# A change to a kernel

A Trainium2 kernel in raw Bass. Each change is traced through the code before it is run; then its result is given, and at the end why.

## The inputs

From the reference program:

~~~python
D_MODEL = 2048
BATCH = 1
SEQ = 256
DEPTH = 1
DEC_BATCH = 8
DEC_SEQ = 8
PAST_LEN = 2048
PAGE_SIZE = 128
MIX_WIDTH = D_MODEL // 2
RWKV_HEAD_DIM = 64
RWKV_HEADS = MIX_WIDTH // RWKV_HEAD_DIM
DECAY_RANK = 64
AAA_RANK = 64
GATE_RANK = 128
SGU_CHUNK = 128
SGU_GROUPS = 8
SGU_GROUP_DIM = MIX_WIDTH // SGU_GROUPS
XATTN_HEADS = 4
XATTN_HEAD_DIM = MIX_WIDTH // XATTN_HEADS
MEM_LEN = 256
N_BRANCH = 3
D_FF = 11 * D_MODEL // 4
CONV_WIDTH = 3
RMS_EPS = 1e-6
LN_EPS = 1e-5
GN_EPS = 64e-5
N_SHIFT = 3 * MIX_WIDTH + DECAY_RANK + AAA_RANK + GATE_RANK
N_IN = N_SHIFT + 2 * MIX_WIDTH + MIX_WIDTH + N_BRANCH * D_MODEL
kernel_name = 'rwkv7_sgu_memxattn_gated_hybrid_step'
_drawn_inputs = setup_inputs
def setup_inputs(seed: int = 0) -> dict:
    key = jax.random.key(seed)
    ks = iter(jax.random.split(key, 48))
    f32 = jnp.float32
    L, D, W, F2 = DEPTH, D_MODEL, MIX_WIDTH, 2 * D_FF
    nrm = lambda shape, s: jax.random.normal(next(ks), shape, f32) * s
    gain = lambda shape: 1.0 + nrm(shape, 0.05)
    return {
        'x_prompt': nrm((BATCH, SEQ, D), 1.0),
        'x_sample': nrm((DEC_BATCH, DEC_SEQ, D), 1.0),
        'mem_prompt': nrm((BATCH, MEM_LEN, D), 1.0),
        'state_wkv': nrm((L, DEC_BATCH, RWKV_HEADS, RWKV_HEAD_DIM, RWKV_HEAD_DIM), 0.3),
        'state_shift': nrm((L, DEC_BATCH, N_SHIFT), 1.0),
        'cache_mem_k': nrm((L, DEC_BATCH, MEM_LEN, XATTN_HEADS, XATTN_HEAD_DIM), 1.0),
        'cache_mem_v': nrm((L, DEC_BATCH, MEM_LEN, XATTN_HEADS, XATTN_HEAD_DIM), 1.0),
        'state_ffn_conv': nrm((L, DEC_BATCH, CONV_WIDTH - 1, F2), 1.0),
        'g_pre_mix': gain((L, D)),
        'w_in': nrm((L, D, N_IN), D ** -0.5),
        'mu_shift': jax.random.uniform(next(ks), (L, N_SHIFT), f32),
        'w0': jax.random.uniform(next(ks), (L, W), f32, -5.0, -0.5),
        'w_decay': nrm((L, DECAY_RANK, W), DECAY_RANK ** -0.5),
        'a0': nrm((L, W), 0.5),
        'w_aaa': nrm((L, AAA_RANK, W), AAA_RANK ** -0.5),
        'w_gate': nrm((L, GATE_RANK, W), GATE_RANK ** -0.5),
        'k_k': 0.85 + nrm((L, W), 0.05),
        'k_a': gain((L, W)),
        'r_k': nrm((L, RWKV_HEADS, RWKV_HEAD_DIM), 0.1),
        'lnx_w': gain((L, W)),
        'lnx_b': nrm((L, W), 0.02),
        'sgu_g': gain((L, W)),
        'sgu_b': nrm((L, W), 0.02),
        'w_s': nrm((L, SGU_GROUPS, SGU_CHUNK, SGU_CHUNK), SGU_CHUNK ** -0.5),
        'b_s': 1.0 + nrm((L, SGU_GROUPS, SGU_CHUNK), 0.1),
        'g_mem': gain((L, D)),
        'w_mem_k': nrm((L, D, W), D ** -0.5),
        'w_mem_v': nrm((L, D, W), D ** -0.5),
        'w_branch': nrm((L, N_BRANCH, W, D), W ** -0.5),
        'w_out': nrm((L, D, D), D ** -0.5),
        'g_post_mix': gain((L, D)),
        'g_pre_ffn': gain((L, D)),
        'w_up': nrm((L, D, F2), D ** -0.5),
        'conv_w': nrm((L, CONV_WIDTH, F2), CONV_WIDTH ** -0.5),
        'conv_b': nrm((L, F2), 0.02),
        'w_down': nrm((L, D_FF, D), D_FF ** -0.5),
        'g_post_ffn': gain((L, D)),
    }
def setup_inputs(seed=0):
    import zlib
    import numpy as np
    out = dict(_drawn_inputs(seed))
    spreads = {}
    factors = {'lnx_b': 6.371, 'sgu_b': 2.835, 'conv_b': 3.433}
    for name, (base, spread) in spreads.items():
        noise = np.random.default_rng([zlib.crc32(name.encode()), seed]).standard_normal(out[name].shape)
        drawn = base * np.exp(spread * noise) if base else spread * noise
        out[name] = __import__('jax').numpy.asarray(drawn.astype(out[name].dtype))
    for name, factor in factors.items():
        out[name] = (out[name] * factor).astype(out[name].dtype)
    return out
~~~

## The kernel

This version passes the check below. Parts that the changes do not touch are left out, as marked.

~~~python
from contextlib import ExitStack, contextmanager
import concourse.bass as bass
from concourse import mybir
F32 = mybir.dt.float32
F32R = mybir.dt.float32r
ALU = mybir.AluOpType
ACT = mybir.ActivationFunctionType
AX_X = mybir.AxisListType.X
ds = bass.ds
P = 128
D = 2048
KD = D // P
TP, NB, TB = 256, 8, 8
TS = NB * TB
T = TP + TS
# ... lines 16 to 37 left out
U_BR = [66, 90, 114]
# ... lines 39 to 48 left out
for _name, _n in PARAMS:
    COL[_name] = _at
    _at += _n // P
NPRM = _at
class Prog:
# ... lines 54 to 59 left out
    def do(self, ins, name=None):
        name = name or self.own
        ins.then_inc(self.sem(name), 1)
        self.n[name] = self.n.get(name, 0) + 1
        self.eng.wait_ge(self.sem(name), self.value(name))
    @contextmanager
    def loop(self, start, end, per):
        with self.eng.Fori(start, end) as i:
# ... lines 68 to 71 left out
            before = dict(self.n)
            yield i
            got = {m: self.n[m] - before.get(m, 0) for m in self.n if self.n[m] != before.get(m, 0)}
# ... lines 75 to 78 left out
def hybrid_step(nc, A, O):
    ctx = ExitStack()
    with ctx:
        sems = {}
        def S(name):
            if name not in sems:
                sems[name] = ctx.enter_context(nc.semaphore(name))
            return sems[name]
# ... lines 87 to 100 left out
        wk = sb("work", [P, 5120])
# ... lines 102 to 113 left out
        bank = [ctx.enter_context(nc.psum_tensor(f"bank{i}", [P, 512], F32)) for i in range(8)]
# ... lines 115 to 140 left out
        def lin(c, k, i):
            return c if not k else k * i + c
        def load_unit(sp, src, c, k=0, i=0):
            if c >= 2 or k:
                count = lin(c - 1, k, i)
                if k:
                    count = sp.to_reg(count)
                    sp.wait_ge(S("hi_done"), 1)
                sp.wait_ge(S("hi_done"), count)
                sp.wait_ge(S("lo_done"), count)
            sp.dma_start(raw[c % 2][:, :].rearrange("p (k n) -> p k n", n=src.shape[2]), src)\
              .then_inc(S(f"raw_loaded{c % 2}"), 16)
        def pe_left(eng, c, k, i, parts_k):
            if c >= NS or k:
                eng.wait_ge(S("parts"), lin(parts_of(c - NS), parts_k, i))
        def hi_unit(act, c, k=0, i=0, pk=None):
            if c >= U_END:
                return
# ... lines 159 to 168 stand in the diff
        def bank_free(pe, t, k=0, i=0):
            if t >= 4:
                pe.wait_ge(S(f"tile_out{t % 4}"), lin(t // 4, k // 4, i))
        def three(pe, out, a_hi, a_lo, b_hi, b_lo, first, last):
            pe.matmul(out, a_hi, b_hi, start=first, stop=False)
            pe.matmul(out, a_hi, b_lo, start=False, stop=False)
            return pe.matmul(out, a_lo, b_hi, start=False, stop=last)
        def pe_group_steps(pe, u, t, xh, xl, units, uk=0, tk=0, i=0, chunks=None):
            for h in range(units):
                pe.wait_ge(S("hi_done"), lin(u + h + 1, uk, i))
                s = (u + h) % NS
                for c in range(2):
                    if h == 0:
                        bank_free(pe, t + c, tk, i)
                    out = bank[(t + c) % 4][:, 0:T]
                    for k in range(8):
# ... lines 185 to 191 left out
                    if c == 0:
                        pe.wait_ge(S("lo_done"), lin(u + h + 1, uk, i))
# ... lines 194 to 203 left out
        def tile_ready(eng, u, pk=0, i=0, part=2):
            eng.wait_ge(S("parts"), lin(parts_of(u) if part == 2 else parts_of(u) - 2 + part, pk, i))
# ... lines 206 to 306 left out
        def mem_hi_part(act, aa, k):
            act.wait_ge(S("mem_g"), k + 1)
            aa.do(act.activation(ah[:, 2 * k:2 * k + 2, 0:MEM], memg(k), ACT.Copy), "mem_hi")
        def entry_act(act, aa):
            act.wait_ge(S("gm_ps"), 1)
            aa.do(act.activation(gm, bank[7][:, 496:512], ACT.Copy), "gm_ready")
# ... lines 313 to 329 left out
        def entry_dve(dve, vv):
# ... lines 331 to 335 left out
            lo_unit(dve, 0)
# ... lines 337 to 340 left out
            lo_unit(dve, 1)
# ... lines 342 to 370 left out
        def parameters_act(act, aa):
            act.wait_ge(S("entry_ps"), 10)
            aa.do(act.activation(prm[:, 0:512], bank[4][:, :], ACT.Copy))
            aa.do(act.activation(prm[:, 512:NPRM], bank[5][:, 0:NPRM - 512], ACT.Copy))
            aa.do(act.activation(zz[:, 1400:1608], bank[5][:, 128:336], ACT.Copy), "prm_ready")
# ... lines 376 to 385 left out
        def mem_pe(pe):
            for u in range(16):
# ... lines 388 to 398 left out
                for tt in range(2):
                    t = 2 * g + tt
                    if u % 4 == 0:
                        bank_free(pe, t)
                    if tt and u < 2:
                        mem_turned(pe, 2 + 4 * u)
                        mem_turned(pe, 3 + 4 * u)
                    if tt and u == 6:
                        parameters_pe(pe)
                    r = slice(128 * tt, 128 * tt + 128)
                    for k in range(4):
                        kk = 4 * (u % 4) + k
                        if u < 4 and tt == 0 and k % 2 == 0:
# ... lines 412 to 415 left out
                    if tt == 0:
                        pe.wait_ge(S("lo_done"), u + 1)
# ... lines 418 to 425 left out
        def xn_hi_part(act, aa, c):
            act.wait_ge(S("x_g"), 4 * c + 4)
            tile_ready(act, 12 + c)
            aa.do(act.activation(ah[:, 4 * c:4 * c + 4, :], mix[:, 4 * c:4 * c + 4, :], ACT.Copy), "xn_hi")
# ... lines 430 to 433 left out
        def mem_act(act, aa):
            for u in range(16):
# ... lines 436 to 452 left out
                if u % 4 == 3:
                    for t in range(2 * (u // 4), 2 * (u // 4) + 2):
# ... lines 455 to 459 left out
                        act.activation(mkv_stage[t % 4], bank[t % 4][:, :], ACT.Copy, scale=rs[:, t % 2:t % 2 + 1])\
# ... lines 461 to 469 left out
        def mem_dve(dve, vv):
# ... lines 471 to 473 left out
            for u in range(16):
# ... lines 475 to 479 left out
                lo_unit(dve, u + 2)
# ... lines 481 to 503 left out
        def mem_pool(pool):
            for t in range(8):
                pool.wait_ge(S(f"tile_out{t % 4}"), t // 4 + 1)
                g, tt = t // 2, t % 2
                dst = O["mem_k"] if g < 2 else O["mem_v"]
                pool.dma_start(dst[128 * tt:128 * tt + 128, 512 * (g % 2):512 * (g % 2) + 512], mkv_stage[t % 4])\
# ... lines 510 to 514 left out
        ATT_P = [(f"ps{n}", f"pp{n}", f"po{n}") for n in range(8)]
# ... lines 516 to 528 left out
        for n in range(8):
            ORDER_RW += ([f"ps{n + 1}"] if n < 7 else []) + [f"pp{n}", f"po{n}"]
        ORDER_RW += ["wz", "wq"]
        AT_STEP, _n = {}, 0
        for name in ORDER_RW:
            _n += STEPS_RW.get(name, 0)
            AT_STEP[name] = _n
        ALL_W = 8 * UNITS_W
        assert AT_STEP["kt0"] >= 66 and _n <= ALL_W, (AT_STEP, ALL_W)
        class Beside:
# ... lines 539 to 546 left out
            def before(self, name):
                self.due(AT_STEP[name])
        def beside_act(act):
            def unit(n):
                hi_unit(act, U_W + n + 2)
            def group(g):
                for c in range(2):
                    b = (T_W + 2 * g + c) % 4
                    tile_ready(act, U_W + 2 * g + 1, part=c + 1)
                    if g < 4:
                        act.activation(q[:, 2 * g + c, 0:T], bank[b][:, 0:T], ACT.Copy).then_inc(S(f"tile_out{b}"), 1)
# ... lines 558 to 561 left out
                    act.activation(rw[:, k, 0:TP], bank[b][:, 0:TP], ACT.Copy, scale=keep_mu[:, k:k + 1])
                    act.activation(s8[:, :, 1:TB], p8[:, :, 1:TB], ACT.Copy, scale=keep_mu[:, k:k + 1])
                    act.activation(last_t.rearrange("p (s k) -> p s k", s=NB + 1)[:, :, k],
                                   bank[b][:, TP - 1:T].rearrange("p (s t) -> p s t", t=1)[:, 0:65:8, 0], ACT.Copy)\
                       .then_inc(S("rw_part"), 1)
            return Beside(1, unit, group)
        def beside_dve(dve):
            def unit(n):
                lo_unit(dve, U_W + n + 2)
# ... lines 571 to 585 left out
        s0t = qr[:, 896:1408].rearrange("p (b v) -> p b v", b=NB)
# ... lines 587 to 593 left out
        v_, alp, be, ka, rh, t_x, t_ad, t_bd, t_bo, t_rt, t_bk, ka_t, t_ck, bon = [wslot(n) for n in range(2, 16)]
# ... lines 595 to 598 left out
        y_, ym, ysq = t_x, zc[:, 0:T], zc[:, T:2 * T]
        cum, ldx, pt = be, ka, t_bk
        rk = t_bo
        kkv, av = rw[:, 24, 0:T], rw[:, 25, 0:T]
        sq = qr[:, 2316:2636]
        wlr = qr[:, 640:896]
        pend_p, pend_s = qr[:, 2176:2180], qr[:, 2180:2188]
        sp_out = qr[0:64, 2188:2316]
        s_out = zz[0:64, 640:1664]
        s0raw = zz[64:128, 640:1664]
        RING = (4, 5, 7)
        PR = {}
        for _n in ["bonus", "ABt", "ABs", "beCt", "beCs", "A2", "B2", "BCt", "BCs", "RT1", "B4", "vkt", "vks", "RT2", "s0t",
                   "Q", "QT", "Z0", "Z0s", "Q2", "QT2", "XB", "Z1", "QT4", "alT", "Z2", "z", "za", "ssq", "Z3", "X4", "St", "Ss",
                   "S1", "X1", "S2", "S4", "S3", "X", "g", "mean", "trp", "var", "tr0", "tr1"]:
            PR[_n] = len(PR)
# ... lines 615 to 628 stand in the diff
            pool.dma_start(O["shift_s"][0:102, :], sh_stage[KSH:128, 0:128]).then_inc(S("shift_stored"), 16)
            pool.dma_start(O["shift_s"][102:208, :], sh_stage[0:106, 128:256]).then_inc(S("shift_stored"), 16)
        def wkv_pool(pool, pp):
            def load_low(j):
                n = slice(128 * j, 128 * j + 128)
                pool.dma_start(wlr[0:64, 0:128], A["w_decay"][:, n]).then_inc(S("pair_in"), 16)
                pool.dma_start(wlr[64:128, 0:128], A["w_aaa"][:, n]).then_inc(S("pair_in"), 16)
            def load_state(j):
                for h in range(2):
                    dst = s0raw.rearrange("v (b h k) -> v b h k", b=NB, h=2)[:, :, h, :]
                    pool.dma_start(dst, A["state_wkv"][:, 2 * j + h].rearrange("b v k -> v b k")).then_inc(S("pair_in"), 16)
            def load_gate(j):
                pool.dma_start(wlr[:, 128:256], A["w_gate"][:, 128 * j:128 * j + 128]).then_inc(S("gate_in"), 16)
            pool.wait_ge(S("at_v"), 3 * NB)
            load_state(0)
            pool.wait_ge(S("heads_lo"), 2)
            load_low(0)
            load_gate(0)
            pool.wait_ge(S("at_ps"), at_base(NB) + 24 - 3)
            pp.do(pool.memset(mixf, 0.0), "mix_zero")
            for j in range(KW):
                pool.wait_ge(S("wkv_ps"), PS0 + NPR * j + PR["bonus"] + 1)
                load_low(min(j + 1, KW - 1))
                pool.wait_ge(S("wkv_ps"), PS0 + NPR * j + PR["s0t"] + 1)
                load_state(min(j + 1, KW - 1))
# ... lines 654 to 659 stand in the diff
                    src = s_out.rearrange("v (b h k) -> v b h k", b=NB, h=2)[:, :, h, :]
                    pool.dma_start(O["wkv_s"][:, 2 * j + h].rearrange("b v k -> v b k"), src).then_inc(S("state_stored"), 16)
                pool.dma_start(O["wkv_p"][2 * j:2 * j + 2].rearrange("h v k -> v h k"),
                               sp_out.rearrange("v (h k) -> v h k", h=2)).then_inc(S("state_stored"), 16)
                if j + 1 < KW:
                    pool.wait_ge(S("wkv_ps"), PS0 + NPR * (j + 1))
                    load_gate(j + 1)
                if j == 3:
                    pool.wait_ge(S("parts"), parts_of(U_BR[1] - 1))
                    for n, dst in enumerate((bh, bl)):
                        pool.dma_start(dst[:, :, :].rearrange("p k t -> p (k t)"), A["sgu_parts"][n]).then_inc(S("sgu_back"), 16)
        def row_(tile):
            return rw[:, slice(tile, tile + 1) if isinstance(tile, int) else ds(tile, 1), 0:T].rearrange("p k t -> p (k t)")
        def prepare_kk(dve, vv, j):
            vv.do(dve.tensor_scalar(kkv, row_(j + 8), pcol("k_k", j), None, ALU.mult))
            vv.do(dve.tensor_tensor(sq, kkv, kkv, ALU.mult), "kk_sq")
# ... lines 676 to 679 left out
        def prepare_shifted(dve, vv, j):
            vv.do(dve.tensor_tensor(ldx, cum, ldx, ALU.subtract), "logs")
            vv.do(dve.tensor_scalar(av, av, 0.5, 0.5, ALU.mult, ALU.add))
        def prepare_k(dve, vv, j, first=False):
            tmp = t_bd if first else row_(j + 15)
            vv.do(dve.tensor_scalar(tmp, av, -1.0, pcol("k_a", j), ALU.add, ALU.mult))
            vv.do(dve.scalar_tensor_tensor(out=row_(j + 8), in0=tmp, scalar=1.0, in1=row_(j + 8), op0=ALU.add, op1=ALU.mult))
# ... lines 687 to 695 left out
        def prepare_ops(dve, vv, j):
            vv.do(dve.tensor_tensor(ka, row_(j + 8), cum, ALU.mult))
            vv.do(dve.tensor_tensor(be, av, cum, ALU.mult))
            vv.do(dve.tensor_tensor(rh, row_(j), pt, ALU.mult), "ops_ready")
        def prepare_rest(dve, vv, j):
            vv.do(dve.scalar_tensor_tensor(out=rk, in0=row_(j), scalar=pcol("r_k", j), in1=row_(j + 8), op0=ALU.mult,
                                           op1=ALU.mult), "rk_ready")
# ... lines 703 to 705 left out
        def wkv_start_dve(dve, vv, beside):
# ... lines 707 to 711 left out
            vv.do(dve.memset(st_[0], 0.0), "ring_out")
            vv.do(dve.memset(st_[1], 0.0), "gated_out")
            for c in range(2):
                vv.do(dve.memset(gs[:, c, :], 0.0), "gate_free")
            beside.before("wq")
            dve.wait_ge(S("wkv_ps"), 3)
            vv.do(dve.tensor_scalar(sq, pbank("ssq")[:, 0:T], 1e-24, None, ALU.max), "ring_out")
# ... lines 719 to 724 left out
            prepare_al(dve, vv, 0)
            beside.due(AT_STEP["wq"] + 20)
            prepare_ops(dve, vv, 0)
            prepare_rest(dve, vv, 0)
            beside.due(10 ** 6)
            for t in range(4):
                dve.wait_ge(S(f"tile_out{t}"), 14 if t >= 2 else 15)
            dve.wait_ge(S("mix_zero"), 1)
        STEPS = {"bonus": 8, "A2": 3, "RT1": 3, "RT2": 3, "Q": 3, "XB": 3, "alT": 4, "Z3": 4, "S1": 3, "S2": 3, "S3": 3,
                 "g": 5, "mean": 2, "var": 1}
        HELD = {"alT": 4, "g": 3}
        STEPS = {PR[_n]: v for _n, v in STEPS.items()}
        assert sum(STEPS.values()) == 48, sum(STEPS.values())
        UNIT_END = [next(p for p in range(NPR) if sum(STEPS.get(x, 0) for x in range(p + 1)) >= 8 * (j + 1)) for j in range(6)]
        def wkv_dve(dve, vv, n):
# ... lines 740 to 746 stand in the diff
                    dve.wait_ge(S("wkv_ps"), PS0 + NPR * i + PR[name] + 1)
                def tt(o, a, b, op, sem=None):
                    vv.do(dve.tensor_tensor(o, a, b, op), sem)
                def plain(o, name, n=T):
                    ps(name)
                    vv.do(dve.tensor_copy(o[:, 0:n], pbank(name)[:, 0:n]), "ring_out")
                def plus(o, name, n=T):
                    ps(name)
                    tt(o[:, 0:n], o[:, 0:n], pbank(name)[:, 0:n], ALU.add, "ring_out")
                def c3(ap):
                    return ap.rearrange("p (c t) -> p c t", t=CH)
                def part(o, name, at, chunks, m, sem=None):
# ... lines 759 to 766 stand in the diff
                    part(t_ad, name, 0, cs, m_ad)
                    part(t_bd, name, k, cs, m_bd)
                    part(t_bo, name, k, states, m_bo, "ring_out")
                for name, cs in (("beCt", TURNED), ("beCs", UPRIGHT)):
                    k = 64 * len(cs)
                    ps(name)
                    vv.do(dve.tensor_copy(zc3[:, cs[0]:cs[-1] + 1, 0:64], c3(pbank(name)[:, 0:k])))
                    tt(zc3[:, cs[0]:cs[-1] + 1, 64:128], c3(pbank(name)[:, k:2 * k]), m_in[:, cs[0]:cs[-1] + 1, :], ALU.mult, "ring_out")
                tt(c5(t_rt), c5(t_ad), bmid(m_id[:, :], NC), ALU.add)
                plain(t_a2, "A2")
                plain(t_b2, "B2")
                for name, cs in (("BCt", TURNED), ("BCs", UPRIGHT)):
                    ps(name)
                    part(t_bk, name, 0, cs, m_st)
                    part(t_ck, name, 64 * len(cs), cs, m_in, "ring_out")
                weights_low(0)
# ... lines 783 to 788 stand in the diff
                plain(zc, "Z0", 512)
                ps("Z0s")
                vv.do(dve.tensor_copy(zc[:, 512:640], pbank("Z0s")[:, 0:128]), "ring_out")
                weights_low(1)
                plain(t_ad, "Q2", TP)
                plain(t_bd, "QT2", TP)
                plain(t_x, "XB")
                plus(zc, "Z1", 512)
                plain(t_rt, "QT4", TP)
                plus(zc, "Z2", 512)
                weights_low(2)
                ps("ssq")
                vv.do(dve.tensor_scalar(sq, pbank("ssq")[:, 0:T], 1e-24, None, ALU.max), "ring_out")
                plus(zc, "Z3", 512)
                ps("X4")
                tt(t_x[:, TP:T], t_x[:, TP:T], pbank("X4")[:, 0:64], ALU.add, "ring_out")
                prepare_logs(dve, vv, i + 1)
                ps("St")
                tt(c3(st_all[:, 0:128]), c3(pbank("St")[:, 0:128]), bc(pend_p[:, 0:2], CH), ALU.mult)
                tt(step_[:, 0:64], pbank("St")[:, 128:192], m_id[:, :], ALU.add, "ring_out")
                ps("Ss")
                tt(c3(st_all[:, 128:256]), c3(pbank("Ss")[:, 0:128]), bc(pend_p[:, 2:4], CH), ALU.mult)
                tt(c3(step_[:, 64:192]), c3(pbank("Ss")[:, 128:256]), bmid(m_id[:, :], 2), ALU.add, "ring_out")
                prepare_shifted(dve, vv, i + 1)
                dve.wait_ge(S("turned_out"), OUT0_A + N_OUT_A * i + OUT_A["s0t"] + 1)
                tt(sam, bmid(t_x[:, TP:T], NB), bc(m_e8[:, :], HD), ALU.mult)
                tt(vtm, bmid(v_t[:, TP:T], NB), bc(m_e8[:, :], HD), ALU.mult, "sam_ready")
                def state(c):
                    ps(f"S{c}")
                    vv.do(dve.scalar_tensor_tensor(out=st_[c], in0=pbank(f"S{c}")[:, 0:64], scalar=pend_p[:, c:c + 1],
                                                   in1=st_[c], op0=ALU.mult, op1=ALU.add), "ring_out")
                state(1)
                ps("X1")
                tt(t_x[:, 64:128], t_x[:, 64:128], pbank("X1")[:, 0:64], ALU.add, "ring_out")
# ... lines 823 to 829 stand in the diff
                state(3)
                ps("X")
# ... lines 832 to 838 stand in the diff
                prepare_rest(dve, vv, i + 1)
                branch(1, 0)
                ps("g")
                vv.do(dve.scalar_tensor_tensor(out=bon, in0=bon, scalar=pcol("lnx_b", i), in1=bank[6][:, 0:T],
                                               op0=ALU.add, op1=ALU.mult))
                ps("mean")
                vv.do(dve.scalar_tensor_tensor(out=ym, in0=pbank("mean")[:, 0:T], scalar=-1.0 / HD, in1=y_,
                                               op0=ALU.mult, op1=ALU.add), "ring_out")
                tt(ysq, ym, ym, ALU.mult, "ym_sq")
                ps("trp")
                dve.wait_ge(S("state_free"), i + 1)
                vv.do(dve.tensor_copy(sp_out, pbank("trp")[0:64, 0:128]), "ring_out")
                vv.do(dve.scalar_tensor_tensor(out=ym, in0=ym, scalar=pcol("lnx_w", i), in1=bank[6][:, 0:T],
                                               op0=ALU.mult, op1=ALU.mult))
                ps("var")
                vv.do(dve.tensor_scalar(ysq, pbank("var")[:, 0:T], 1.0 / HD, GN_EPS, ALU.mult, ALU.add), "ring_out")
                prepare_ops(dve, vv, i + 1)
                branch(1, 1)
                dve.wait_ge(S("gn_sqrt"), i + 1)
# ... lines 858 to 867 stand in the diff
            aa.do(act.activation(sh_stage[:, 0:128], bank[4][:, 0:128], ACT.Copy), "shift_stage")
            aa.do(act.activation(sh_stage[0:106, 128:256], bank[4][0:106, 128:256], ACT.Copy), "shift_stage")
        def prepare_act(act, aa, j, ps=None, beside=None):
            if beside:
# ... lines 872 to 877 stand in the diff
                    aa.do(act.activation(v_t[:, c:c + k], o[:, 0:k], ACT.Copy))
                    aa.do(act.activation(ka_t[:, c:c + k], o[:, k:2 * k], ACT.Copy), "turned_out")
                for name, dst, n in (("s0t", qr[:, 896:1408], 512), ("alT", alp_t, 192)):
                    ps(name)
                    aa.do(act.activation(dst[:, 0:n], pbank(name)[:, 0:n], ACT.Copy), "turned_out")
                ps("z")
            else:
                act.wait_ge(S("wkv_ps"), 1)
            aa.do(act.activation(ldx, pbank("z")[:, 0:T], ACT.Tanh, scale=0.5,
                                 bias=half_b[:, ds(j, 1) if ps else slice(0, 1)]), "low_out")
            if ps:
                ps("za")
            else:
                act.wait_ge(S("wkv_ps"), 2)
            aa.do(act.activation(av, pbank("za")[:, 0:T], ACT.Tanh, scale=0.5,
                                 bias=half_b[:, ds(j + 8, 1) if ps else slice(8, 9)]), "low_out")
            act.wait_ge(S("logs"), j + 1)
# ... lines 895 to 899 left out
            if ps:
                act.wait_ge(S("ring_out"), OUT0 + N_OUT * (j - 1) + OUT["ssq"] + 1)
            else:
                act.wait_ge(S("ring_out"), 2)
# ... lines 904 to 906 left out
            if ps:
                ps("mean")
                act.wait_ge(S("ring_out"), OUT0 + N_OUT * j)
                aa.do(act.activation(ysq, ysq, ACT.Sqrt), "gn_sqrt")
                for m in range(2):
                    ps(f"tr{m}")
                    aa.do(act.activation(s_out[:, 512 * m:512 * m + 512], pbank(f"tr{m}")[0:64, :], ACT.Copy), "turned_out")
            else:
                aa.do(act.activation(v_, row_(j + 16), ACT.Copy), "turned_out")
            act.wait_ge(S("ops_ready"), j + 1)
            aa.do(act.activation(v_, row_(j + 16), ACT.Copy), "v_copied")
        def wkv_act(act, aa, n):
            with aa.loop(4 * n, 4 * n + 4, {"act": 2, "low_out": 2, "exps": 3, "kk_root": 1, "v_copied": 1, "gn_sqrt": 1, "turned_out": N_OUT_A}) as i:
# ... lines 920 to 924 left out
                def ps(name):
                    stream(PR[name])
                    act.wait_ge(S("wkv_ps"), PS0 + NPR * i + PR[name] + 1)
                prepare_act(act, aa, i + 1, ps)
# ... lines 929 to 932 left out
        def wkv_start_pe(pe, steps):
# ... lines 934 to 939 left out
            for h, name in enumerate(("z", "za")):
                r = slice(64 * h, 64 * h + 64)
                pe.matmul(pbank(name)[:, 0:T], wlr[r, 0:128], wa_in[r, :], start=True, stop=True).then_inc(S("wkv_ps"), 1)
            products(STEPS_RW["wq"])
            pe.wait_ge(S("kk_sq"), 1)
            pe.matmul(pbank("ssq")[:, 0:T], blk[:, :], sq, start=True, stop=True).then_inc(S("wkv_ps"), 1)
            products(ALL_W)
            pe.wait_ge(S("low_out"), 2)
        def wkv_pe(pe, n):
            u, t = U_BR[n], T_BR[n]
            for i in range(4 * n, 4 * n + 4):
# ... lines 951 to 953 left out
                        cu, ct = u - 24 * n + 3 * g, t - 32 * n + 4 * g
                        yield from pe_group_steps(pe, cu, ct, ah, al_, 2, 6, 8, i)
                        if n == 0:
                            pe.wait_ge(S("heads_lo"), 4)
                        else:
                            pe.wait_ge(S("sgu_back"), 32)
                        yield from pe_group_steps(pe, cu + 2, ct + 2, bh, bl, 1, 6, 8, i)
                steps = stream()
                def wait(name, value):
                    pe.wait_ge(S(name), value)
                def begin(name, *needs, ahead=0):
                    p = PR[name]
                    assert p == done[0] + ahead, name
                    for _ in range(STEPS.get(p, 0) - HELD.get(name, 0)):
                        next(steps, None)
                    if p < 3:
# ... lines 970 to 978 stand in the diff
                        else:
                            need.append(before)
                    by_dve, by_act = [OUT[m] for m in need if m in OUT], [OUT_A[m] for m in need if m in OUT_A]
                    if by_dve:
                        wait("ring_out", OUT0 + N_OUT * i + 1 + max(by_dve))
                    if by_act:
                        wait("turned_out", OUT0_A + N_OUT_A * i + 1 + max(by_act))
                    return pbank(name)
                def end(ins):
                    ins.then_inc(S("wkv_ps"), 1)
                    done[0] += 1
                def heads(out, pairs, start=True, stop=True, **kw):
                    for m, (a, b) in enumerate(pairs):
                        for h in range(2):
                            r = slice(64 * h, 64 * h + 64)
# ... lines 994 to 1013 left out
                def both(turned, upright, a1, b1, a2, b2):
                    t, s = begin(turned), begin(upright, ahead=1)
                    if turned == "ABt":
                        wait("ops_ready", i + 1)
# ... lines 1018 to 1040 left out
                o = begin("bonus")
                wait("rk_ready", i + 1)
                end(pe.matmul(o[:, 0:T], blk[:, :], rk, start=True, stop=True))
                both("ABt", "ABs", alp, be, be, alp)
                both("beCt", "beCs", be, None, be, rh)
# ... lines 1046 to 1050 left out
                o_t, o = begin("vkt"), begin("vks", ahead=1)
# ... lines 1052 to 1064 left out
                o = begin("s0t")
# ... lines 1066 to 1077 left out
                o = begin("alT")
                into_chunk(ch(o, 1), ch(alp, 2), m_id, 2)
                into_chunk(ch(o, 2), ch(alp, 3), m_id, 3).then_inc(S("al_upright"), 1)
                for _ in range(HELD["alT"]):
# ... lines 1082 to 1091 left out
                wait("kk_sq", i + 2)
                end(pe.matmul(o[:, 0:T], blk[:, :], sq, start=True, stop=True))
                apply("Z3", t_rt, range(NCK), "Z2")
                o = begin("X4", "s0t")
                end(heads(o[:, 0:64], [(alm[:, b, :], s0t[:, b, :]) for b in range(NB)]))
                o_t, o = begin("St", "Z3"), begin("Ss", ahead=1)
                wait("turned_out", OUT0_A + N_OUT_A * i + 1 + OUT_A["alT"])
# ... lines 1099 to 1127 left out
                wait("gated_out", i + 1)
# ... lines 1129 to 1142 left out
                wait("ring_out", OUT0 + N_OUT * i + 1 + OUT["X"])
# ... lines 1144 to 1148 left out
                for b in range(NB):
                    w = slice(TP + 8 * b, TP + 8 * b + 8)
                    last = heads(bank[6][:, w], [(s0t[:, b, :], rh[:, w])], start=False, stop=b == NB - 1, skip_group_check=True)
# ... lines 1152 to 1202 left out
        def guv_dve(dve, vv):
            vv.do(dve.memset(q[:, :, T:XT_], 0.0), "q_pad")
            with dve.Fori(0, 2) as i:
                for h in range(4):
                    lo_unit(dve, U_GUQ + 2 + h, 4, i)
# ... lines 1208 to 1210 left out
            for u in range(U_GUQ + 8, U_GUQ + 12):
                lo_unit(dve, u + 2)
# ... lines 1213 to 1215 left out
            for u in range(U_GUQ + 12, U_GUQ + 16):
# ... lines 1217 to 1219 left out
                lo_unit(dve, u + 2)
# ... lines 1221 to 1241 left out
        def sgu_dve(dve, vv, beside):
            for t in range(4):
                dve.wait_ge(S(f"tile_out{t}"), T_W // 4)
            beside.before("g1")
# ... lines 1246 to 1251 left out
            beside.before("rep")
# ... lines 1253 to 1262 left out
            for g in range(8):
                beside.before(f"gate{g}")
# ... lines 1265 to 1270 left out
        def sgu_act(act, aa, beside):
# ... lines 1272 to 1275 left out
            beside.before("g1")
# ... lines 1277 to 1279 left out
            aa.do(act.activation(bs_row[:, :, TP:T].rearrange("o g (b t) -> o g b t", b=NB),
                                 bs_row[:, :, 0:64].rearrange("o g (b t) -> o g b t", b=NB)[:, :, 0:1, :].broadcast_to([1, 8, NB, 8]),
                                 ACT.Copy), "bs_samples")
            for f in range(6):
                beside.before(f"vt{f}")
                act.wait_ge(S("sgu_ps"), 6 + f)
                m = TS if f >= 4 else P
                aa.do(act.activation(vtok[0:m, f // 2, 512 * (f % 2):512 * (f % 2) + 512], bank[4 + f % 4][0:m, :], ACT.Copy), "vt_out")
            beside.before("gate7")
            act.wait_ge(S("gated"), 8)
            aa.do(act.activation(bh[:, :, :], gu, ACT.Copy), "bh_ready")
# ... lines 1291 to 1387 left out
        def attn_dve(dve, vv, beside):
            def queries(b):
                vv.do(dve.tensor_copy(qb, q[:, :, TP + 8 * b:TP + 8 * b + 32]), "qb")
            beside.before("kt0")
# ... lines 1392 to 1394 left out
            for b in range(NB):
                base = at_base(b)
                beside.before(f"sc{b}")
# ... lines 1398 to 1401 left out
                beside.before(f"pt{b}")
                dve.wait_ge(S("at_ps"), base + 4)
                vv.do(dve.tensor_copy(pr_t, bank[5][:, 0:MEM]), "at_v")
                beside.before(f"oo{b}")
                dve.wait_ge(S("at_ps"), base + 7)
                vv.do(dve.tensor_copy(o_tok, bank[7][:, 0:MEM]), "at_v")
                beside.before(f"ot{b}")
# ... lines 1409 to 1412 left out
            beside.before("ps0")
            softmax_max(dve, vv, NB, base + 1)
            for n in range(8):
# ... lines 1416 to 1418 left out
                beside.before(f"pp{n}")
# ... lines 1420 to 1423 left out
                beside.before(f"po{n}")
# ... lines 1425 to 1432 left out
        def attn_act(act, aa, beside):
            def kts(b, f):
                act.wait_ge(S("at_ps"), at_base(b - 1) + KT_PS[f] if b else f + 1)
                aa.do(act.activation(kts_[b % 2][:, 2 * f:2 * f + 2, :], bank[KT_BANK[f]][:, :].rearrange("p (d m) -> p d m", d=2),
                                     ACT.Copy), "kt_out")
# ... lines 1438 to 1441 left out
            beside.before("kt0")
            for f in range(4):
                kts(0, f)
            for b in range(NB):
                beside.before(f"sc{b}")
                exps(b)
                beside.before(f"ka{b}")
                kts(b + 1, 0)
                kts(b + 1, 1)
                beside.before(f"kb{b}")
                kts(b + 1, 2)
                kts(b + 1, 3)
            for n in range(8):
                beside.before(f"pp{n - 1}" if n else "ps0")
                exps(NB + n)
                if n >= 2 and n % 2 == 0:
                    beside.before(f"po{n - 1}")
# ... lines 1459 to 1461 left out
            beside.before("wz")
            split_heads_act(act, aa, 3)
        def attn_pe(pe, steps):
# ... lines 1465 to 1534 left out
            def scores(n):
                h, t = n // 2, n % 2
                products(f"ps{n}")
# ... lines 1538 to 1561 left out
        def split_heads_act(act, aa, h):
            act.wait_ge(S("at_v"), 3 * NB + 4 * h + 4)
            act.wait_ge(S("sgu_away"), 32)
            aa.do(act.activation(bh[:, 2 * h:2 * h + 2, :], q[:, 2 * h:2 * h + 2, 0:T], ACT.Copy), "heads_hi")
# ... lines 1566 to 1569 left out
        def low_act(act, aa):
# ... lines 1571 to 1574 left out
            aa.do(act.activation(wa_in[64:128, :], rw[64:128, 24, 0:T], ACT.Copy), "sig_g")
            aa.do(act.activation(sg, rw[:, 25, 0:T], ACT.Tanh, scale=0.5), "sig_g")
        def branch_act_unit(act, j, i):
            hi_unit(act, U_BR[0] + j + 2, 6, i)
            if j % 3 == 1:
                for c in range(2):
                    t = T_BR[0] + 4 * (j // 3) + c
                    tile_ready(act, U_BR[0] + j, 12, i, c + 1)
                    act.wait_ge(S("gate_free"), 4 * i + 2 * (j // 3) + c + 1)
                    act.activation(gs[:, c, :], bank[t % 4][:, 0:T], ACT.Tanh, scale=0.5).then_inc(S(f"tile_out{t % 4}"), 1)
        def add_branch(dve, vv, n, g, c, i):
# ... lines 1586 to 1588 left out
            tile_ready(dve, U_BR[0] + 3 * g + 2, 12, i, c + 1)
# ... lines 1590 to 1595 left out
        def branch_pe(pe):
            with pe.Fori(8, 12) as i:
                for g in range(2):
                    pe_group(pe, U_BR[0] + 3 * g, T_BR[0] + 4 * g, ah, al_, 2, 6, 8, i)
                    pe.wait_ge(S("bl_ready"), 2)
                    pe_group(pe, U_BR[0] + 3 * g + 2, T_BR[0] + 4 * g + 2, bh, bl, 1, 6, 8, i)
        def branch_act(act, aa):
            tile_ready(act, U_BR[2] - 1)
            act.wait_ge(S("gated_out"), KW + 1)
            aa.do(act.activation(bh[:, :, :], rw[:, 0:KW, 0:T], ACT.Copy), "bh_ready")
# ... lines 1606 to 1608 left out
            for j in range(5):
                branch_act_unit(act, j, 11)
            tile_ready(act, U_OUT - 2)
            for c in range(3):
                out_hi_part(act, aa, c)
            branch_act_unit(act, 5, 11)
        def out_hi_part(act, aa, c):
            act.wait_ge(S("gate_free"), 38 + 4 * c)
            aa.do(act.activation(ah[:, 4 * c:4 * c + 4, :], mix[:, 4 * c:4 * c + 4, :], ACT.Copy, scale=0.5), "mx_hi")
        def out_lo_part(dve, vv, c):
            dve.wait_ge(S("mx_hi"), c + 1)
            vv.do(dve.scalar_tensor_tensor(out=al_[:, 4 * c:4 * c + 4, :], in0=mix[:, 4 * c:4 * c + 4, :], scalar=0.5,
                                           in1=ah[:, 4 * c:4 * c + 4, :], op0=ALU.mult, op1=ALU.subtract), "mx_lo")
        def branch_dve(dve, vv):
            dve.wait_ge(S("bh_ready"), 2)
            vv.do(dve.tensor_tensor(bl[:, :, :], rw[:, 0:KW, 0:T], bh[:, :, :], ALU.subtract), "bl_ready")
# ... lines 1625 to 1631 stand in the diff
                lo_unit(dve, U_BR[0] + 2 + h, 6, 11)
            for c in range(2):
                add_branch(dve, vv, 2, 0, c, 11)
            for h in range(2):
                lo_unit(dve, U_BR[0] + 5 + h, 6, 11)
            out_lo_part(dve, vv, 0)
            out_lo_part(dve, vv, 1)
            for c in range(2):
                add_branch(dve, vv, 2, 1, c, 11)
            lo_unit(dve, U_BR[0] + 7, 6, 11)
            out_lo_part(dve, vv, 2)
            out_lo_part(dve, vv, 3)
        mo = wk[:, 0:5120].rearrange("p (k t) -> p k t", k=KD)
        red, rstd = zz[:, 640:960], zz[:, 960:1280]
        def square_act(act, n, src, k=0, i=0):
            act.wait_ge(S("squares_added"), lin(n + (3 if n >= KD else 1), k, i))
            act.activation(gs[:, n % 2, :], src, ACT.Square).then_inc(S("tile_squares"), 1)
        def add_squares_dve(dve, n, k=0, i=0):
            dve.wait_ge(S("tile_squares"), lin(n + 1, k, i))
            dve.wait_ge(S("squares_added"), lin(n + (4 if n >= KD else 2), k, i))
            dve.tensor_tensor(red, red, gs[:, n % 2, :], ALU.add).then_inc(S("squares_added"), 1)
        def start_squares_dve(dve, before):
            for n in range(2):
                dve.memset(red, 0.0).then_inc(S("squares_added"), 1)
                dve.wait_ge(S("squares_added"), before + n + 1)
# ... lines 1657 to 1660 left out
        def out_act(act, aa):
# ... lines 1662 to 1664 left out
            with act.Fori(0, 4) as i:
                for g in range(2):
                    hi_unit(act, U_OUT + 2 * g + 2, 4, i)
                    for c in range(2):
# ... lines 1669 to 1671 left out
                        act.activation(mo[:, ds(4 * i + 2 * g + c, 1), :].rearrange("p k t -> p (k t)"),
                                       bank[t % 4][:, 0:T], ACT.Copy, scale=prm[:, ds(4 * i + COL["g_post_mix"] + 2 * g + c, 1)])\
                           .then_inc(S(f"tile_out{t % 4}"), 1)
                    hi_unit(act, U_OUT + 2 * g + 3, 4, i)
        def out_dve(dve, vv):
# ... lines 1677 to 1679 left out
            with dve.Fori(0, 3) as i:
                for g in range(2):
                    lo_unit(dve, U_OUT + 2 + 2 * g, 4, i)
                    for c in range(2):
                        add_squares_dve(dve, 2 * g + c, 4, i)
                    lo_unit(dve, U_OUT + 3 + 2 * g, 4, i)
            for g in range(2):
                lo_unit(dve, U_OUT + 14 + 2 * g)
                for c in range(2):
                    add_squares_dve(dve, 12 + 2 * g + c)
                if g == 0:
                    lo_unit(dve, U_OUT + 15)
# ... lines 1692 to 1725 left out
        def res_act(act, aa):
# ... lines 1727 to 1731 left out
            aa.do(act.activation(bank[1][:, 0:T], rstd, ACT.Copy), "r_copied")
# ... lines 1733 to 1736 left out
            for c in range(8):
                act.wait_ge(S("hn"), 2 * (c + 1))
                aa.do(act.activation(ah[:, 2 * c:2 * c + 2, :], mo[:, 2 * c:2 * c + 2, :], ACT.Copy), "hn_hi")
            for f in range(3):
                act.wait_ge(S("cst_ps"), f + 1)
                w = 512 if f < 2 else 384
                aa.do(act.activation(rwr[:, 5552 + 512 * f:5552 + 512 * f + w], bank[4 + f][:, 0:w], ACT.Copy), "cst_out")
        def res_dve(dve, vv):
# ... lines 1745 to 1759 left out
            for c in range(8):
# ... lines 1761 to 1765 left out
                if c == 4:
                    lo_unit(dve, U_FFN + 1)
# ... lines 1768 to 1798 left out
        def first_up_pe(pe, u, t):
            for c in range(2):
                bank_free(pe, t + c)
            for h in range(2):
# ... lines 1803 to 1811 left out
                pe.wait_ge(S("lo_done"), u + h + 1)
# ... lines 1813 to 1823 left out
        def down_tile_pe(pe, u, tt, g, c4, at=0, k=0, i=0):
            if c4 == 0:
                pe.wait_ge(S("lo_done"), lin(u + g + 1, 12 if k else 0, i))
            s = (u + g) % NS
            bank_free(pe, tt, 24 if k else 0, i)
            for kk in range(4):
                o = 512 * kk + 128 * c4
                last = three(pe, bank[tt % 4][:, 0:T], hi[s][:, o:o + P], lo[s][:, o:o + P],
                             bh[:, at + kk, :], bl[:, at + kk, :], kk == 0, kk == 3)
            last.then_inc(S("parts"), 1)
        def down_pe(pe, u, t, k=0, i=0, c=0):
            pe.wait_ge(S("ff_lo"), lin(c, 2 if k else 0, i))
# ... lines 1836 to 1838 left out
        U_LAST, T_LAST = U_FFN + 8 + 12 * (NCH - 2), T_FFN + 8 + 24 * (NCH - 2)
# ... lines 1840 to 1905 left out
        def ffn_act(act, aa):
            def rows(u, t, q, g, k=0, i=0):
                tk, pk = (24, 32) if k else (0, 0)
                for c in range(2):
                    l, b = 2 * g + c, (t + c) % 4
                    if q >= 4:
                        act.wait_ge(S("ext_free"), lin(q + c - 3, 8 if k else 0, i))
                    tile_ready(act, u, pk, i, c + 1)
                    act.activation(ext[:, l, 2:2 + TP], bank[b][:, 0:TP], ACT.Copy)
                    act.activation(smp_c(ext)[:, l, :, 2:2 + TB], bank[b][:, TP:T].rearrange("p (b t) -> p b t", b=NB),
                                   ACT.Copy).then_inc(S(f"tile_out{b}"), 1)
# ... lines 1917 to 1922 left out
            def split(turn, at=0):
                act.wait_ge(S("ff"), turn + 1)
                aa.do(act.activation(bh[:, at:at + 4, 0:TP], cval[:, :, 0:TP], ACT.Copy), "ff_hi")
                aa.do(act.activation(bh[:, at:at + 4, TP:T].rearrange("p k (b t) -> p k b t", b=NB), smp_c(cval)[:, :, :, 0:TB], ACT.Copy),
# ... lines 1927 to 1965 left out
            for n in range(16):
                if n < 6:
                    for m in (2 * n, 2 * n + 1):
                        c, k = m // 3, m % 3
                        act.wait_ge(S("h_ps"), m + 1)
                        aa.do(act.activation(y_stage[k][:, 512 * c:512 * c + 512], bank[4 + m % 3][0:token_rows(k), :], ACT.Copy),
                              "h_turned")
                elif 8 <= n < 12:
                    f = n - 8
                    act.wait_ge(S("lo_done"), U_END - 1)
                    act.wait_ge(S("tail_ps"), f + 1)
                    w = 512 if f < 3 else 128
                    aa.do(act.activation(tail_stage[:, 512 * f:512 * f + w], bank[4 + (12 + f) % 3][:, 0:w], ACT.Copy), "tail_out")
                tt = T_LAST + 24 + n
                act.wait_ge(S(f"tile_out{tt % 4}"), tt // 4 + 1)
# ... lines 1981 to 1983 left out
        def ffn_dve(dve, vv):
            def conv(t, q, k=0, i=0):
                l, half = q % 4, q // 4 % 2
                dst = cval if half else cgate
                dve.wait_ge(S(f"tile_out{t % 4}"), lin(t // 4 + 1, 6 if k else 0, i))
# ... lines 1989 to 2012 left out
            def lo(u, k=0, i=0):
                lo_unit(dve, u + 2, 12 if k else 0, i, 32 if k else 0)
            def down_tile(u, t, g, c, k=0, i=0):
                tt = t + 4 * g + c
                b = tt % 4
                dve.wait_ge(S("parts"), lin(parts_of(u + g) - 3 + c, 32 if k else 0, i))
                f = facc[:, 4 * g + c, :]
                dve.tensor_tensor(f, f, bank[b][:, 0:T], ALU.add).then_inc(S(f"tile_out{b}"), 1)
                dve.wait_ge(S(f"tile_out{b}"), lin(tt // 4 + 1, 6 if k else 0, i))
# ... lines 2022 to 2147 left out
        def _(sp):
# ... lines 2149 to 2164 left out
            for n, b in enumerate((2, 1, 0)):
                with sp.Fori(0, 4) as i:
                    for g in range(2):
                        for h in range(2):
                            load_unit(sp, kv(A["w_in"], 8 * h, 512 * i + NSH + 3 * W + D * b + 256 * g), U_BR[n] + 3 * g + h, 6, i)
                        load_unit(sp, kv(A["w_branch"][b], 0, 512 * i + 256 * g), U_BR[n] + 3 * g + 2, 6, i)
# ... lines 2171 to 2174 left out
            def up(half, c, k, i, chunk=0):
                for g in range(2):
                    for h in range(2):
                        n0 = half * DFF + 256 * g + 512 * (1 if k else chunk)
                        load_unit(sp, kv(A["w_up"], 8 * h, lin(n0, 512 if k else 0, i)), c + 2 * g + h, 12 if k else 0, i)
# ... lines 2180 to 2277 left out
~~~

## The check

Each version is built for the chip and then run in the instruction-level simulator with its race detector on. The run must end, and the outputs must be finite and agree with the reference within bounds. A version can fail by a data race, a semaphore race, a deadlock, NaN or inf, wrong values, a read of memory that it has not written, or a refusal by the build. The simulator fills memory that was never written with NaN and refuses most reads of bytes that still belong to an earlier tile.

## Change 1, to the kernel above

~~~diff
--- before.py
+++ after.py
@@ -159,10 +159,12 @@
             act.wait_ge(S(f"raw_loaded{c % 2}"), lin(16 * (c // 2 + 1), 8 * k, i))
             pe_left(act, c, k, i, 2 * k if pk is None else pk)
             act.activation(hi[c % NS][:, :], raw[c % 2][:, :], ACT.Copy).then_inc(S("hi_done"), 1)
-        def lo_unit(dve, c, k=0, i=0, pk=None):
+        def lo_unit(dve, c, k=0, i=0, pk=None, in_turn=False):
             if c >= U_END:
                 return
             dve.wait_ge(S("hi_done"), lin(c + 1, k, i))
+            if in_turn:
+                dve.wait_ge(S("lo_done"), lin(c, k, i))
             pe_left(dve, c, k, i, 2 * k if pk is None else pk)
             dve.tensor_tensor(lo[c % NS][:, :], raw[c % 2][:, :], hi[c % NS][:, :], ALU.subtract)\
                .then_inc(S("lo_done"), 1)
@@ -615,14 +617,14 @@
         NPR = len(PR)
         OUT, OUT_A = {}, {}
         for _n in PR:
-            if _n in ("vkt", "vks", "s0t", "alT", "tr0", "tr1"):
+            if _n in ("bonus", "vkt", "vks", "s0t", "alT", "tr0", "tr1"):
                 OUT_A[_n] = len(OUT_A)
             elif _n not in ("z", "za", "g"):
                 OUT[_n] = len(OUT)
         N_OUT, N_OUT_A = len(OUT), len(OUT_A)
         PS0, OUT0, OUT0_A = 3, 2, 1
         def pbank(name):
-            return bank[6] if name == "g" else bank[RING[PR[name] % 3]]
+            return bank[6] if name in ("g", "beCs") else bank[RING[PR[name] % 3]]
         def shift_pool(pool):
             pool.wait_ge(S("shift_stage"), 2)
             pool.dma_start(O["shift_p"], sh_stage[0:KSH, 0:128]).then_inc(S("shift_stored"), 16)
@@ -654,6 +656,8 @@
                 if j:
                     pool.wait_ge(S("state_stored"), 48 * j)
                 pp.do(pool.memset(rwr[:, KSH * T + 250:KSH * T + 251], 0.0), "state_free")
+                for h in (3, 4, 5):
+                    lo_unit(pool, U_BR[j // 4] - 24 * (j // 4) + h + 2, 6, j, in_turn=True)
                 pool.wait_ge(S("turned_out"), OUT0_A + N_OUT_A * (j + 1))
                 pool.wait_ge(S("ring_out"), OUT0 + N_OUT * j + OUT["trp"] + 1)
                 for h in range(2):
@@ -740,7 +744,7 @@
             u = U_BR[n]
             with vv.loop(4 * n, 4 * n + 4, PER_V) as i:
                 def weights_low(j):
-                    lo_unit(dve, u - 24 * n + j + 2, 6, i)
+                    lo_unit(dve, u - 24 * n + j + 2, 6, i, in_turn=j == 0)
                 def branch(g, c):
                     add_branch(dve, vv, n, g, c, i)
                 def ps(name):
@@ -759,8 +763,6 @@
                     k = len(chunks)
                     m = m[:, chunks[0]:chunks[0] + k, :] if len(m.shape) == 3 else bmid(m[:, :], k)
                     tt(c5(o)[:, chunks[0]:chunks[0] + k], c3(pbank(name)[:, at:at + 64 * k]), m, ALU.mult, sem)
-                ps("bonus")
-                tt(bon, pbank("bonus")[:, 0:T], row_(i + 16), ALU.mult, "ring_out")
                 for name, cs in (("ABt", TURNED), ("ABs", UPRIGHT)):
                     k, states = 64 * len(cs), tuple(c for c in cs if c < NCK)
                     ps(name)
@@ -783,6 +785,8 @@
                 plus(t_rt, "RT1")
                 plain(t_bd, "B4")
                 plus(t_rt, "RT2")
+                dve.wait_ge(S("turned_out"), OUT0_A + N_OUT_A * i + OUT_A["bonus"] + 1)
+                tt(bon, bon, row_(i + 16), ALU.mult)
                 prepare_kk(dve, vv, i + 1)
                 plain(t_a2, "Q", TP)
                 plain(t_b2, "QT", TP)
@@ -823,7 +827,6 @@
                 prepare_k(dve, vv, i + 1)
                 state(2)
                 branch(0, 0)
-                weights_low(3)
                 ps("S4")
                 tt(sam, pbank("S4")[:, :].rearrange("p (b v) -> p b v", b=NB), s0t, ALU.add)
                 tt(sam, sam, bc(pend_s, HD), ALU.mult, "ring_out")
@@ -832,7 +835,6 @@
                 tt(t_x[:, 128:TP], t_x[:, 128:TP], pbank("X")[:, 0:128], ALU.add, "ring_out")
                 branch(0, 1)
                 prepare_norm(dve, vv, i + 1)
-                weights_low(4)
                 prepare_al(dve, vv, i + 1)
                 dve.wait_ge(S("y_ps"), i + 1)
                 vv.do(dve.tensor_copy(y_, bank[6][:, 0:T]), "y_out")
@@ -858,10 +860,9 @@
                 vv.do(dve.reciprocal(ysq, ysq))
                 tt(ym, ym, ysq, ALU.mult)
                 tt(row_(i), ym, bon, ALU.add, "gated_out")
-                weights_low(5)
         def bmid(ap, n):
             return ap.rearrange("p (o t) -> p o t", o=1).broadcast_to([ap.shape[0], n, ap.shape[1]])
-        PER_V = {"dve": 32, "kk_sq": 1, "logs": 1, "ring_out": N_OUT, "rk_ready": 1, "ops_ready": 1,
+        PER_V = {"dve": 33, "kk_sq": 1, "logs": 1, "ring_out": N_OUT, "rk_ready": 1, "ops_ready": 1,
                  "sam_ready": 1, "y_out": 1, "ym_sq": 1, "gated_out": 1, "gate_free": 4}
         def shift_act(act, aa):
             act.wait_ge(S("last_ps"), 1)
@@ -872,6 +873,9 @@
                 beside.before("wq")
             if ps:
                 i = j - 1
+                ps("bonus")
+                act.wait_ge(S("gated_out"), j)
+                aa.do(act.activation(bon, pbank("bonus")[:, 0:T], ACT.Copy), "turned_out")
                 for name, c, k in (("vkt", 0, 128), ("vks", 128, 192)):
                     ps(name)
                     o = pbank(name)
@@ -970,9 +974,9 @@
                         wait("ring_out", OUT0 + N_OUT * i)
                         wait("turned_out", OUT0_A + N_OUT_A * i)
                     need = list(needs)
-                    if p >= 3 and name != "g":
+                    if p >= 3 and name not in ("g", "beCs"):
                         before = list(PR)[p - 3]
-                        if before == "g":
+                        if before in ("g", "beCs"):
                             before = list(PR)[p - 6]
                         if before in ("z", "za"):
                             wait("low_out", 2 * i + 3 + (before == "za"))
@@ -1625,7 +1629,7 @@
             with vv.loop(8, 11, {"gate_free": 4}) as i:
                 for g in range(2):
                     for h in range(3):
-                        lo_unit(dve, U_BR[0] + 3 * g + 2 + h, 6, i)
+                        lo_unit(dve, U_BR[0] + 3 * g + 2 + h, 6, i, in_turn=g + h == 0)
                     for c in range(2):
                         add_branch(dve, vv, 2, g, c, i)
             for h in range(3):
~~~

### Trace

1. The hunks, in order.
- `lo_unit` gains `in_turn`, an extra wait on `lo_done`.
- `bonus` moves from `OUT` to `OUT_A`, and `beCs` moves to `bank[6]`.
- The Pool loop gains three `lo_unit(pool, ...)` per `j`, touching raw, hi, lo, `hi_done`, `parts`, `lo_done`.
- `weights_low(0)` waits in turn; `weights_low(3)`, `(4)`, `(5)` leave DVE.
- DVE's PSUM product for `bonus` is removed. After `RT2` come a `turned_out` wait and an SBUF product into `bon`.
- `PER_V["dve"]` goes from 32 to 33.
- ACT copies `bonus` to `bon` after a `gated_out` wait.
- `begin` treats `beCs` like `g`.
- `branch_dve` takes its first unit of each trip in turn.

2. Unit numbers. Pool uses `U_BR[j // 4] - 24 * (j // 4) + h + 2` with k=6. For j=0 the base is 66; for j=4 it is 90-24=66. So the unit is 6j+68+h for h=3,4,5: 71..73 at j=0, 89..91 at j=3, 95..97 at j=4, 113..115 at j=7. DVE covers 68..70, then 74..76. `branch_dve` resumes at i=8 with 68+48=116. No unit is skipped or done twice.

3. Can two incrementers of `lo_done` meet one wait out of order? Pool's unit 71 waits `lo_done` >= 71, which needs all of DVE's 68..70. Units 72 and 73 wait for 72 and 73. DVE's next, unit 74, waits for 74, hence Pool's 73. Units 75 and 76 follow on DVE's in-order queue. At i=8 the wait is 116, met by Pool's 115. Every increment is ordered with the other engine's, so the PE and SP waits keep their meaning.

4. Are Pool's operands safe? It reads raw and hi after `hi_done` >= c+1, and ACT waited on `raw_loaded` before that. It overwrites lo after `parts` for unit c-NS, with step 12 per trip, the same as `2 * k`. SP refills raw only after `lo_done` >= c-1. All operands are SBUF tiles, which GpSimd may use; cores work on their own partitions, and no Pool instruction reads the result. Pool contends with DVE for the shared port, which costs time only. The declarations of hi and lo are left out, so their dtypes are not seen.

5. Can Pool stall the chain? Before unit 71+6j it waits for `s0t` of trip j and for the stores of j-1, and it issues `state_free` first, so DVE's `state_free` wait near `trp` does not hang behind the lo units. PE's cumulative steps are bonus 8, A2 11, RT1 14, RT2 17, Q 20, XB 23, alT 27, Z3 31, S1 34, S2 37, S3 40, g 45, mean 47, var 48. Unit 71 starts at step 41, in `g`. Pool's lo for it needs unit 69 finished, which is step 32, in S1. Pool's lo 73 needs unit 71 finished, step 48, before the `var` product. Nothing of PE between there and tr1 needs Pool beyond `state_free`. PE's next trip starts with unit 72, whose lo Pool made before its `turned_out` wait. No cycle in the printed waits. The body of ACT's `stream` is left out; DVE's removed `weights_low(5)` needed the same hi unit in the same trip.

6. At j=3 Pool additionally waits for `parts_of(89)` and reloads bh and bl. Unit 89 is 71+18, whose lo Pool itself issued earlier in that trip. That closes.

7. `bonus` counts. `turned_out` per trip is bonus, vkt, vks, s0t, alT, tr0, tr1: seven, equal to the length of `OUT_A`. ACT issues them in `PR` order, bonus first. Base 1 comes from the start copy. Trip 0 gives bonus value 2, DVE waits for 1+0+0+1=2; trip 7 wants 1+49+1=51. `ring_out` loses one entry and one increment. The plain DVE product adds one to `dve`, giving 33. Balanced.

8. Is `bon` overwritten too early? ACT in trip i passes j=i+1 and waits `gated_out` >= i+1. The start memset gives 1, and trip i-1's last operation, the last reader of `bon`, gives i+1. At trip 0 the slot's earlier tenants matter: ACT also needs the bonus product, which needs `rk_ready` 1, after DVE's preparation. The tenants' lines are left out.

9. Does the `gated_out` wait close a cycle? DVE's end of i-1 needs `gn_sqrt`, which ACT issued in trip i-1, and `branch(1, 1)`, whose parts PE finished by `var` of i-1. ACT's gate group for that branch ends at unit 70, S3. Nothing from trip i is needed. PE's `beCt` of trip i then waits for ACT's copy.

10. Is v still present at the later product? `row_(i + 16)` is overwritten by `prepare_k(i + 1)`, whose tmp is `row_(i + 1 + 15)`, the same row. That stands after `X1`; the new product stands before `prepare_kk`. It reads the old value. `bon` is next used at `g`.

11. The removed `ps("bonus")` also covered `rk`, which is `t_bo`. DVE's first write to `t_bo` now follows `ps("ABt")`, a higher `wkv_ps` count. The PSUM skill page says matmuls complete in program order, so bonus has read `rk` by then.

12. Ring banks. bonus 4, ABt 5, ABs 7, beCt 4, beCs 6, A2 7, B2 4, BCt 5. `beCt` waits for bonus, now by `by_act`. BCt at p=7 sees `beCs` at p-3 and falls back to p-6=1, ABt, the true previous tenant of bank 5. Correct.

13. Bank 6. The previous readers are DVE's `bon` product after `g` and the `ym` product after `trp`; both precede the `var` ring increment on serialised DVE. PE's `begin` with p<3 waits for all of trip i-1's `ring_out`. The next writer is the y group, far after `beCs`; RT1 at p=9 already waits for B2's output, later than DVE's `beCs` read. Could `beCs` leave written bits that spoil y's `start=False` products? `g` already wrote columns 0:T of this bank before the next y, so y has to clear such bits itself; its opening matmul is left out. A `start` clears the whole bank in its quadrants, which also covers bits from the `beCs` columns.

14. Weighing. No fault is found in counts, banks or order. The riskiest new access is Pool's write of lo alternating with DVE's, closed by `dve.wait_ge(S("lo_done"), lin(c, k, i))` under `in_turn`; next is ACT's write of `bon`, closed by `act.wait_ge(S("gated_out"), j)`. Residual doubt lies in unseen slot tenants and `stream`. The forecast is a pass.

Verdict before the run: it passes the check (chance of passing: 83 in 100).

### Result

The version passed the check. It also gave the right result on a Trainium2 chip.

## Why change 1 passed

A near version failed with a data race:

~~~text
RaceCondition: Single-core race (core 0)
WRITE(work) without proper synchronization with prior op READ(work) which is DVE instruction #458, but this WRITE is only synchronized with DVE instructions through #453.
Prior Instruction I-4762 : DVE TensorTensor out=[dt.float32@rw_set:R[DVE_tmp_4767][[8576, 128], [1, 320]]] in=[dt.float32@work_set:[[5120, 128], [1, 320]], dt.float32@work_set+4800:[[5120, 128], [1, 320]]] op=AluOpType.add  update:S[gated_out]++1
[cut]
~~~

From that version to this one:

~~~diff
--- before.py
+++ after.py
@@ -875,4 +875,5 @@
                 i = j - 1
                 ps("bonus")
+                act.wait_ge(S("gated_out"), j)
                 aa.do(act.activation(bon, pbank("bonus")[:, 0:T], ACT.Copy), "turned_out")
                 for name, c, k in (("vkt", 0, 128), ("vks", 128, 192)):
~~~

ACT now writes `bon` itself: `act.activation(bon, pbank("bonus")[:, 0:T], ACT.Copy)`. DVE used to do this in its own queue, after its last read of the previous trip, `tt(row_(i), ym, bon, ALU.add, "gated_out")`.

The PE side does not supply that order. For `bonus`, `begin` waits for the previous trip's `ring_out`, whose last increment is at `var`, and `rk_ready` is raised earlier still. After `var`, DVE runs `prepare_ops`, `branch(1, 1)`, the reciprocal and the multiply before that add.

`act.wait_ge(S("gated_out"), j)` closes the gap. With j = i + 1, the start memset gives 1 and trips 0 to i-1 give i more, so the wait passes only after the previous add.

The near version lacks only that line. Its message names the add: one input at `work_set+4800`, which is slot 15 of 320 columns, the last of `range(2, 16)`, hence `bon`; it carries `update:S[gated_out]++1`. The write was ordered only through DVE #453, against the read at #458. #453 is likely the `ops_ready` product, which ACT awaits before `v_copied`. The writing instruction is cut from the message and is likely the `bonus` copy. The rule, that a write on another engine needs a wait covering the last read, comes from the message.

The trace in hindsight. Step 8 decided it: it counted `gated_out` as 1 + i against j = i + 1 and named the last reader of `bon`, which is the read that the near version's message names. Step 9 rightly adds that this wait makes no cycle.

Recounted: units 71..73 to 113..115, resumption at 116, seven `turned_out` per trip, waits 2 and 51, 48 steps, and the ring banks. 

Step 5 takes NS as 2 although its line is left out; it also rests on the unseen `stream`. Step 13 assumes an unseen opening y matmul. Steps 4 and 8 leave dtypes and earlier slot tenants open. The simulator's pass settles these doubts for the checker, and the separate chip run gave right values.

To carry over. When a write to a reused SBUF slot moves from the engine that last reads it to another engine, find that last read in the previous loop trip and check for a wait that covers it, since a semaphore raised earlier in that trip does not.
